# Forget-gate log-sigmoid chain moved to a token-major layout, with its matmul order and handshakes reworked, and the scalar engine's step order changed in the attention pipeline

A Trainium2 kernel in raw Bass, reviewed for correctness before it was run.

## The reference

~~~python
import jax, jax.numpy as jnp
from jax import lax
import numpy as np
D_MODEL = 1024
BATCH = 1
SEQ = 1024
DEPTH = 2
DEC_BATCH = 8
DEC_SEQ = 16
PAST_LEN = 128
CHUNK = 64
N_HEADS = 16
HEAD_DIM = D_MODEL // N_HEADS
N_A_LAYERS = DEPTH // 2
N_B_LAYERS = DEPTH - N_A_LAYERS
BAND_CHUNKS = 8
BAND_PAST = BAND_CHUNKS * CHUNK
REL_CLIP = 128
N_REL = 2 * REL_CLIP + 1
D_FF = ((8 * D_MODEL // 3 + 255) // 256) * 256
Q_BLOCK = 128
EPS = 1e-6
NEG_INF = -1e30
kernel_name = "fox_yoco_chunkband_stream_step"
def rms_norm(x, g):
    xf = x.astype(jnp.float32)
    y = xf * lax.rsqrt(jnp.mean(xf * xf, axis=-1, keepdims=True) + EPS)
    return (y * g.astype(jnp.float32)).astype(x.dtype)
def swiglu(x, w_gate_up, w_down):
    gate, up = jnp.split(x @ w_gate_up, 2, axis=-1)
    return (jax.nn.silu(gate) * up) @ w_down
def split_heads(t):
    return t.reshape(t.shape[0], t.shape[1], N_HEADS, HEAD_DIM)
def merge_heads(t):
    return t.reshape(t.shape[0], t.shape[1], D_MODEL)
def fox_project(h, w_in, b_f):
    proj = h @ w_in
    q, k, v, f = jnp.split(proj, [D_MODEL, 2 * D_MODEL, 3 * D_MODEL], axis=-1)
    logf = jax.nn.log_sigmoid((f + b_f).astype(jnp.float32))
    return split_heads(q), split_heads(k), split_heads(v), logf
def fox_attention_prompt(q, k, v, logf):
    bsz, s_len = q.shape[0], q.shape[1]
    scale = HEAD_DIM ** -0.5
    cum = jnp.transpose(jnp.cumsum(logf, axis=1), (0, 2, 1))
    key_pos = jnp.arange(s_len)
    def block(i):
        start = i * Q_BLOCK
        qb = lax.dynamic_slice_in_dim(q, start, Q_BLOCK, axis=1)
        cq = lax.dynamic_slice_in_dim(cum, start, Q_BLOCK, axis=2)
        s = jnp.einsum('bqhd,bkhd->bhqk', qb, k).astype(jnp.float32) * scale
        s = s + cq[..., :, None] - cum[..., None, :]
        qpos = start + jnp.arange(Q_BLOCK)
        s = jnp.where(key_pos[None, :] <= qpos[:, None], s, NEG_INF)
        p = jax.nn.softmax(s, axis=-1).astype(v.dtype)
        return jnp.einsum('bhqk,bkhd->bqhd', p, v)
    out = lax.map(block, jnp.arange(s_len // Q_BLOCK))
    return jnp.moveaxis(out, 0, 1).reshape(bsz, s_len, N_HEADS, HEAD_DIM)
def fox_attention_sample(q, k_all, v_all, logf_all, past):
    t_len = q.shape[1]
    scale = HEAD_DIM ** -0.5
    cum = jnp.transpose(jnp.cumsum(logf_all, axis=1), (0, 2, 1))
    s = jnp.einsum('bqhd,bkhd->bhqk', q, k_all).astype(jnp.float32) * scale
    s = s + cum[..., past:, None] - cum[..., None, :]
    qpos = past + jnp.arange(t_len)
    kpos = jnp.arange(k_all.shape[1])
    s = jnp.where(kpos[None, :] <= qpos[:, None], s, NEG_INF)
    p = jax.nn.softmax(s, axis=-1).astype(v_all.dtype)
    return jnp.einsum('bhqk,bkhd->bqhd', p, v_all)
def rel_index(dist):
    return jnp.clip(dist, -REL_CLIP, REL_CLIP) + REL_CLIP
def band_attention_prompt(q, k, v, rel_bias):
    bsz, s_len = q.shape[0], q.shape[1]
    scale = HEAD_DIM ** -0.5
    band = BAND_PAST + CHUNK
    pad = ((0, 0), (BAND_PAST, 0), (0, 0), (0, 0))
    kp = jnp.pad(k, pad)
    vp = jnp.pad(v, pad)
    qi = jnp.arange(CHUNK)
    kj = jnp.arange(band)
    bias = rel_bias[:, rel_index(qi[:, None] + BAND_PAST - kj[None, :])].astype(jnp.float32)
    def chunk(c):
        qs = lax.dynamic_slice_in_dim(q, c * CHUNK, CHUNK, axis=1)
        ks = lax.dynamic_slice_in_dim(kp, c * CHUNK, band, axis=1)
        vs = lax.dynamic_slice_in_dim(vp, c * CHUNK, band, axis=1)
        s = jnp.einsum('bqhd,bkhd->bhqk', qs, ks).astype(jnp.float32) * scale + bias
        key_pos = c * CHUNK - BAND_PAST + kj
        s = jnp.where((key_pos >= 0)[None, :], s, NEG_INF)
        p = jax.nn.softmax(s, axis=-1).astype(vs.dtype)
        return jnp.einsum('bhqk,bkhd->bqhd', p, vs)
    out = lax.map(chunk, jnp.arange(s_len // CHUNK))
    return jnp.moveaxis(out, 0, 1).reshape(bsz, s_len, N_HEADS, HEAD_DIM)
def band_attention_sample(q, k_all, v_all, rel_bias, past):
    t_len, l_len = q.shape[1], k_all.shape[1]
    w_len = l_len - t_len
    scale = HEAD_DIM ** -0.5
    qpos = past + jnp.arange(t_len)
    kpos = past - w_len + jnp.arange(l_len)
    qc = qpos // CHUNK
    kc = kpos // CHUNK
    mask = (kc[None, :] <= qc[:, None]) & (kc[None, :] >= qc[:, None] - BAND_CHUNKS)
    bias = rel_bias[:, rel_index(qpos[:, None] - kpos[None, :])].astype(jnp.float32)
    s = jnp.einsum('bqhd,bkhd->bhqk', q, k_all).astype(jnp.float32) * scale + bias
    s = jnp.where(mask, s, NEG_INF)
    p = jax.nn.softmax(s, axis=-1).astype(v_all.dtype)
    return jnp.einsum('bhqk,bkhd->bqhd', p, v_all)
def shared_kv(h, g_kv, w_kv):
    kb, vb = jnp.split(rms_norm(h, g_kv) @ w_kv, 2, axis=-1)
    return split_heads(kb), split_heads(vb)
def setup_inputs(seed: int = 0) -> dict:
    key = jax.random.key(seed)
    ks = jax.random.split(key, 24)
    f32 = jnp.float32
    d_in = D_MODEL ** -0.5
    b_len = min(BAND_PAST, PAST_LEN)
    nrm = lambda k, shape, s: jax.random.normal(k, shape, f32) * s
    return {
        "x_prompt": nrm(ks[0], (BATCH, SEQ, D_MODEL), 1.0),
        "x_sample": nrm(ks[1], (DEC_BATCH, DEC_SEQ, D_MODEL), 1.0),
        "cache_a_k": nrm(ks[2], (N_A_LAYERS, DEC_BATCH, PAST_LEN, N_HEADS, HEAD_DIM), 1.0),
        "cache_a_v": nrm(ks[3], (N_A_LAYERS, DEC_BATCH, PAST_LEN, N_HEADS, HEAD_DIM), 1.0),
        "cache_a_logf": jax.nn.log_sigmoid(3.0 + nrm(ks[4], (N_A_LAYERS, DEC_BATCH, PAST_LEN, N_HEADS), 1.0)),
        "cache_b_k": nrm(ks[5], (DEC_BATCH, b_len, N_HEADS, HEAD_DIM), 1.0),
        "cache_b_v": nrm(ks[6], (DEC_BATCH, b_len, N_HEADS, HEAD_DIM), 1.0),
        "g_attn": 1.0 + nrm(ks[7], (DEPTH, D_MODEL), 0.02),
        "w_a_in": nrm(ks[8], (N_A_LAYERS, D_MODEL, 3 * D_MODEL + N_HEADS), d_in),
        "b_a_f": 3.0 + nrm(ks[9], (N_A_LAYERS, N_HEADS), 0.5),
        "w_a_out": nrm(ks[10], (N_A_LAYERS, D_MODEL, D_MODEL), d_in),
        "w_b_q": nrm(ks[11], (N_B_LAYERS, D_MODEL, D_MODEL), d_in),
        "rel_bias": nrm(ks[12], (N_B_LAYERS, N_HEADS, N_REL), 0.5),
        "w_b_out": nrm(ks[13], (N_B_LAYERS, D_MODEL, D_MODEL), d_in),
        "g_kv": 1.0 + nrm(ks[14], (D_MODEL,), 0.02),
        "w_kv": nrm(ks[15], (D_MODEL, 2 * D_MODEL), d_in),
        "g_ffn": 1.0 + nrm(ks[16], (DEPTH, D_MODEL), 0.02),
        "w_gate_up": nrm(ks[17], (DEPTH, D_MODEL, 2 * D_FF), d_in),
        "w_down": nrm(ks[18], (DEPTH, D_FF, D_MODEL), D_FF ** -0.5),
        "g_final": 1.0 + nrm(ks[19], (D_MODEL,), 0.02),
    }
def reference(x_prompt, x_sample, cache_a_k, cache_a_v, cache_a_logf, cache_b_k, cache_b_v,
              g_attn, w_a_in, b_a_f, w_a_out, w_b_q, rel_bias, w_b_out, g_kv, w_kv,
              g_ffn, w_gate_up, w_down, g_final):
    past = cache_a_k.shape[2]
    h = x_prompt
    ak_p, av_p, alf_p = [], [], []
    kb_p = vb_p = None
    for l in range(DEPTH):
        if l < N_A_LAYERS:
            q, k, v, lf = fox_project(rms_norm(h, g_attn[l]), w_a_in[l], b_a_f[l])
            h = h + merge_heads(fox_attention_prompt(q, k, v, lf)) @ w_a_out[l]
            ak_p.append(k); av_p.append(v); alf_p.append(lf)
        else:
            j = l - N_A_LAYERS
            if j == 0:
                kb_p, vb_p = shared_kv(h, g_kv, w_kv)
            q = split_heads(rms_norm(h, g_attn[l]) @ w_b_q[j])
            h = h + merge_heads(band_attention_prompt(q, kb_p, vb_p, rel_bias[j])) @ w_b_out[j]
        h = h + swiglu(rms_norm(h, g_ffn[l]), w_gate_up[l], w_down[l])
    y_prompt = rms_norm(h, g_final)
    keep_p = min(BAND_PAST, kb_p.shape[1])
    new_b_k_p = kb_p[:, kb_p.shape[1] - keep_p:]
    new_b_v_p = vb_p[:, vb_p.shape[1] - keep_p:]
    h = x_sample
    ak_s, av_s, alf_s = [], [], []
    kb_all = vb_all = None
    for l in range(DEPTH):
        if l < N_A_LAYERS:
            q, k, v, lf = fox_project(rms_norm(h, g_attn[l]), w_a_in[l], b_a_f[l])
            k_all = jnp.concatenate([cache_a_k[l].astype(k.dtype), k], axis=1)
            v_all = jnp.concatenate([cache_a_v[l].astype(v.dtype), v], axis=1)
            lf_all = jnp.concatenate([cache_a_logf[l].astype(jnp.float32), lf], axis=1)
            h = h + merge_heads(fox_attention_sample(q, k_all, v_all, lf_all, past)) @ w_a_out[l]
            ak_s.append(k); av_s.append(v); alf_s.append(lf)
        else:
            j = l - N_A_LAYERS
            if j == 0:
                kb_new, vb_new = shared_kv(h, g_kv, w_kv)
                kb_all = jnp.concatenate([cache_b_k.astype(kb_new.dtype), kb_new], axis=1)
                vb_all = jnp.concatenate([cache_b_v.astype(vb_new.dtype), vb_new], axis=1)
            q = split_heads(rms_norm(h, g_attn[l]) @ w_b_q[j])
            h = h + merge_heads(band_attention_sample(q, kb_all, vb_all, rel_bias[j], past)) @ w_b_out[j]
        h = h + swiglu(rms_norm(h, g_ffn[l]), w_gate_up[l], w_down[l])
    y_sample = rms_norm(h, g_final)
    keep_s = cache_b_k.shape[1]
    new_b_k_s = kb_all[:, kb_all.shape[1] - keep_s:]
    new_b_v_s = vb_all[:, vb_all.shape[1] - keep_s:]
    return (y_prompt, y_sample,
            jnp.stack(ak_p, 0), jnp.stack(av_p, 0), jnp.stack(alf_p, 0), new_b_k_p, new_b_v_p,
            jnp.stack(ak_s, 0), jnp.stack(av_s, 0), jnp.stack(alf_s, 0), new_b_k_s, new_b_v_s)
_drawn_inputs = setup_inputs
def setup_inputs(seed=0):
    import zlib
    import numpy as np
    out = dict(_drawn_inputs(seed))
    spreads = {}
    factors = {'g_attn': 2.803, 'g_kv': 2.877, 'g_ffn': 2.837, 'g_final': 2.835}
    for name, (base, spread) in spreads.items():
        noise = np.random.default_rng([zlib.crc32(name.encode()), seed]).standard_normal(out[name].shape)
        drawn = base * np.exp(spread * noise) if base else spread * noise
        out[name] = __import__('jax').numpy.asarray(drawn.astype(out[name].dtype))
    for name, factor in factors.items():
        out[name] = (out[name] * factor).astype(out[name].dtype)
    return out
~~~

## The kernel before

This version passed the check below.

Parts that the change does not touch are left out, as marked.

~~~python
from contextlib import ExitStack
import concourse.bass as bass
from concourse import mybir
F32 = mybir.dt.float32
F32R = mybir.dt.float32r
ALU = mybir.AluOpType
ACT = mybir.ActivationFunctionType
P = 128
D = 1024
KC = D // P
HEADS = 16
HD = 64
PAIRS = HEADS // 2
QT = 8
NT = QT + 1
TOK = NT * P
STREAMS = 8
NEW = 16
CACHED = 128
KT = QT + STREAMS + 1
DFF = 2816
GW = 256
GROUPS = DFF // GW
GC = GW // P
PIECES = 4
WC = 512
EPS = 1e-6
NEG = -1e30
BIG = 3.0e38
SCALE = HD ** -0.5
BAND_TILES = 4
REL = 128
NREL = 2 * REL + 1
TOEP = (BAND_TILES + 1) * P + P
# ... lines 35 to 40 left out
class Phase:
    def __init__(self, nc, name):
        self.nc, self.name, self.ctx, self.sems = nc, name, ExitStack(), []
    def sem(self, what):
        self.sems.append(self.nc.alloc_semaphore(f"{self.name}_{what}"))
        return self.sems[-1]
    def sb(self, what, shape, dt=F32):
        return self.ctx.enter_context(self.nc.sbuf_tensor(f"{self.name}_{what}", shape, dt))
    def ps(self, what, shape):
        return self.ctx.enter_context(self.nc.psum_tensor(f"{self.name}_{what}", shape, F32))
# ... lines 51 to 71 left out
def stream_mask(pool, one, out, made):
# ... lines 73 to 75 left out
    for view, width, fill in ((one[:], NEW, 1.0), (out[:, 0:STREAMS * CACHED], CACHED, 0.0),
                              (out[:, STREAMS * CACHED:], NEW, 0.0)):
        view = view.rearrange("p (b k) -> p b k", b=STREAMS)
        pool.affine_select(out=view, in_=view, compare_op=ALU.not_equal, fill=fill, base=0,
                           pattern=[[-1, STREAMS], [0, width]], channel_multiplier=1).then_inc(made, 1)
class Norm:
    def __init__(self, ph, h, ident, half, xh, xl, ptr, x_in=None):
# ... lines 83 to 99 left out
    def rsqrt(self, pool, t):
        pool.wait_ge(self.squared, t + 1)
        pool.tensor_scalar(self.ms[:, t:t + 1], self.ss[:, t:t + 1], 1.0 / D, EPS,
                           ALU.mult, ALU.add).then_inc(self.mean_ready, 1)
        pool.wait_ge(self.mean_ready, t + 1)
        pool.tensor_tensor(out=self.rs[:, t:t + 1], in0=self.ms[:, t:t + 1], in1=self.half[:],
                           op=ALU.pow).then_inc(self.rs_ready, 1)
    def scaled(self, dve, t):
        dve.wait_ge(self.rs_ready, t + 1)
        if t >= 2:
            dve.wait_ge(self.turned, 2 * (t - 1))
        dve.tensor_scalar(self.xn[:, t % 2, :], self.h[:, t, :], self.rs[:, t:t + 1], None,
                          ALU.mult).then_inc(self.xn_ready, 1)
    def turn(self, pe, t):
        pe.wait_ge(self.xn_ready, t + 1)
        if t:
            pe.wait_ge(self.low_ready, 2 * t)
        for half in range(2):
            for j in range(4):
                c = 4 * half + j
                last = pe.transpose(self.ptr[:, half, j * P:(j + 1) * P],
                                    self.xn[:, t % 2, c * P:(c + 1) * P], self.ident[:])
            last.then_inc(self.turned, 1)
    def views(self, half, t):
        cols = slice(t * P, (t + 1) * P)
        src = self.ptr[:, half, :].rearrange("p (c n) -> p c n", c=4)
        return self.xh[:, 4 * half:4 * half + 4, cols], self.xl[:, 4 * half:4 * half + 4, cols], src
    def high(self, act, t):
        for half in range(2):
            xh, _, src = self.views(half, t)
            act.wait_ge(self.turned, 2 * t + half + 1)
            act.activation(xh, src, ACT.Copy).then_inc(self.high_ready, 1)
    def low(self, dve, t):
        for half in range(2):
            xh, xl, src = self.views(half, t)
            dve.wait_ge(self.high_ready, 2 * t + half + 1)
            dve.tensor_tensor(xl, src, f32(xh), ALU.subtract).then_inc(self.low_ready, 1)
    def ready(self, pe, t):
        pe.wait_ge(self.low_ready, 2 * t + 2)
class Turned:
# ... lines 140 to 152 left out
    def fetch(self, sp, t):
        if t >= 2:
            sp.wait_ge(self.low_ready, t - 1)
        sp.dma_start(self.raw[:, t % 2], self.src[:, t * P:(t + 1) * P].rearrange("(c p) n -> p c n", p=P)
                     ).then_inc(self.loaded[t % 2], 16)
    def high(self, act, t):
        act.wait_ge(self.loaded[t % 2], 16 * (t // 2 + 1))
        act.activation(self.xh[:, :, t * P:(t + 1) * P], self.raw[:, t % 2], ACT.Copy).then_inc(self.high_ready, 1)
    def low(self, dve, t):
        dve.wait_ge(self.high_ready, t + 1)
        dve.tensor_tensor(self.xl[:, :, t * P:(t + 1) * P], self.raw[:, t % 2],
                          f32(self.xh[:, :, t * P:(t + 1) * P]), ALU.subtract).then_inc(self.low_ready, 1)
    def ready(self, pe, t):
        pe.wait_ge(self.low_ready, t + 1)
def split_high(act, high, raw, gain, c):
    if gain is None:
        return act.activation(high, raw, ACT.Copy)
    return act.activation(high, raw, ACT.Copy, scale=gain[:, c:c + 1])
def split_low(dve, low, raw, high, gain, c):
    if gain is None:
        return dve.tensor_tensor(low, raw, f32(high), ALU.subtract)
# ... lines 174 to 181 left out
def dense_block(nc, name, h, ident, half, w_of, kinds, gain_of=lambda n: None, turned_src=None,
# ... lines 183 to 185 left out
    NS, NTS, NCS = 3, 3, 2
# ... lines 187 to 207 left out
    with Phase(nc, name) as ph:
        xh = ph.sb("xh", [P, KC, TOK], F32R)
        xl = ph.sb("xl", [P, KC, TOK], F32R)
        with Phase(nc, name + "w") as pw:
# ... lines 212 to 275 left out
            def empty(eng, ck, t):
# ... lines 277 to 289 left out
                else:
                    part = h[:, t, n * WC:(n + 1) * WC]
                    eng.tensor_tensor(part, acc[:, t % 3, :], part, ALU.add).then_inc(acc_used, 1)
            def turn_tile(pe, ck, t):
                before = ck.before["turns"][0]
# ... lines 295 to 299 left out
            def turned_high(act, ck, t):
                before = ck.before["turns"][0]
                wait(act, t_done, before + t + 1)
                wait_turned_slot(act, ck, t)
                act.activation(th[:, t % NTS, :].bitcast(F32R), kt[:], ACT.Copy).then_inc(th_done, 1)
            def wait_turned_slot(eng, ck, t):
                before = ck.before["turned"][t % NTS]
# ... lines 307 to 311 left out
            def turned_low(dve, ck, t):
                before = ck.before["turns"][0]
                wait(dve, th_done, before + t + 1)
                dve.tensor_tensor(tl[:, t % NTS, :].bitcast(F32R), kt[:], th[:, t % NTS, :],
                                  ALU.subtract).then_inc(tl_done, 1)
            def turn_cached(pe, ck, t):
                before = ck.before["cturns"][0]
# ... lines 319 to 324 left out
            def cached_high(act, ck, t):
# ... lines 326 to 329 left out
                wait(act, c_stored[t % NCS], 16 * (before + here))
                act.activation(ch[:, t % NCS, :].bitcast(F32R), ct[:], ACT.Copy).then_inc(ch_done, 1)
            def cached_low(dve, ck, t):
                before = ck.before["cturns"][0]
                wait(dve, ch_done, before + t + 1)
                dve.tensor_tensor(cl[:, t % NCS, :].bitcast(F32R), ct[:], ch[:, t % NCS, :],
                                  ALU.subtract).then_inc(cl_done, 1)
            def turned_before(ck):
                return ck.n > 0 and kinds[ck.n - 1] in ("q", "k")
# ... lines 339 to 351 left out
            with nc.Block() as block:
                @block.sync
                def _(sp):
# ... lines 355 to 412 left out
                    if turning:
                        for i in range(NTS):
                            sp.wait_ge(t_stored[i], 16 * totals["turned"][i])
                    if "k" in kinds:
                        for i in range(NCS):
# ... lines 418 to 423 left out
                def _(act):
# ... lines 425 to 427 left out
                    def chunk(ck):
                        first = ck.n == 0
                        for t in range(NT):
                            if first:
                                if t:
                                    src.high(act, t)
                                if t + 2 < NT:
                                    src.squares(act, t + 2)
# ... lines 436 to 479 left out
                        first = ck.n == 0
                        for t in range(NT):
                            if first:
                                if t == 0:
                                    src.turn(pe, 0)
                                if t + 1 < NT:
                                    src.turn(pe, t + 1)
                                src.ready(pe, t)
                            multiply(pe, ck.n, t)
                            if first and storing:
                                if t:
                                    after_tile(pe, ck, t - 1, turn_tile, turn_cached)
                                if t == NT - 1:
                                    after_tile(pe, ck, t, turn_tile, turn_cached)
                            elif storing:
                                after_tile(pe, ck, t, turn_tile, turn_cached)
                    chunks_of(pe, chunk)
                    leftover(pe, turn_tile)
        if gate:
            gate(xh, xl)
def gate_block(nc, xh, xl, ident, gain, wf_ap, bf_ap, clf_ap, lf_p, lf_s, negcum, cq):
    with Phase(nc, "gate") as ph:
        wraw = ph.sb("wraw", [P, KC, HEADS])
        wh = ph.sb("wh", [P, KC, HEADS], F32R)
        wl = ph.sb("wl", [P, KC, HEADS], F32R)
        bf = ph.sb("bf", [HEADS, 1])
        clf = ph.sb("clf", [P, STREAMS, HEADS])
        tri = ph.sb("tri", [P, P])
        trib = ph.sb("trib", [P, P])
        z = ph.sb("z", [HEADS, TOK])
        u = ph.sb("u", [HEADS, TOK])
        w = ph.sb("w", [HEADS, TOK])
        e = ph.sb("e", [HEADS, TOK])
        lf = ph.sb("lf", [P, NT, HEADS])
        cum = ph.sb("cum", [HEADS, KT * P])
        ncum = ph.sb("ncum", [HEADS, KT * P])
        pf = ph.ps("pf", [P, 3, WC])
        pc = ph.ps("pc", [P, 5, WC])
        loaded, split, made = ph.sem("loaded"), ph.sem("split"), ph.sem("made")
        f_ready, chain, lnd = ph.sem("f_ready"), ph.sem("chain"), ph.sem("lnd")
        turned, lf_ready, summed, cq_turned, cq_ready = (ph.sem(s) for s in
            ("turned", "lf_ready", "summed", "cq_turned", "cq_ready"))
        stored = ph.sem("stored")
        spans = [(0, WC), (WC, WC), (2 * WC, TOK - 2 * WC)]
        with nc.Block() as block:
            @block.sync
            def _(sp):
                with nc.allow_non_contiguous_dma("small"):
                    sp.dma_start(wraw[:], wf_ap.rearrange("(c p) n -> p c n", p=P)).then_inc(loaded, 16)
                    sp.dma_start(bf[:], bf_ap.rearrange("(h o) -> h o", o=1)).then_inc(loaded, 16)
                    sp.dma_start(clf[:], clf_ap.rearrange("b k h -> k b h")).then_inc(loaded, 16)
                    sp.wait_ge(lf_ready, 1)
                    sp.dma_start(lf_p.rearrange("(t p) h -> p t h", p=P), lf[:, 0:QT, :]).then_inc(stored, 16)
                    sp.dma_start(lf_s, lf[:, QT, :]).then_inc(stored, 16)
                    sp.wait_ge(chain, 7 + QT + 3)
                    sp.dma_start(negcum, ncum[:]).then_inc(stored, 16)
                    sp.wait_ge(stored, 48)
            @block.gpsimd
            def _(pool):
                pool.memset(tri[:], 1.0).then_inc(made, 1)
                pool.wait_ge(made, 1)
                pool.affine_select(out=tri[:], in_=tri[:], compare_op=ALU.is_ge, fill=0.0, base=0,
                                   pattern=[[1, P]], channel_multiplier=-1).then_inc(made, 1)
                pool.wait_ge(made, 2)
                pool.affine_select(out=trib[:].rearrange("p (b n) -> p b n", b=STREAMS),
                                   in_=tri[:].rearrange("p (b n) -> p b n", b=STREAMS),
                                   compare_op=ALU.is_ge, fill=0.0, base=0,
                                   pattern=[[-NEW, STREAMS], [0, NEW]], channel_multiplier=1).then_inc(made, 1)
            @block.scalar
            def _(act):
                act.wait_ge(split, 1)
                act.activation(wh[:], wraw[:], ACT.Copy).then_inc(split, 1)
                act.wait_ge(chain, 2)
                act.activation(u[:], u[:], ACT.Exp, scale=-1.0).then_inc(lnd, 1)
                act.wait_ge(chain, 3)
                act.activation(w[:], w[:], ACT.Ln).then_inc(lnd, 1)
                act.wait_ge(turned, 1)
                act.activation(lf[:], pf[:, 0, 0:NT * HEADS].rearrange("p (t h) -> p t h", t=NT),
                               ACT.Copy).then_inc(lf_ready, 1)
                act.wait_ge(cq_turned, 1)
                act.activation(cq[:], pf[:, 1, 0:NT * HEADS].rearrange("p (t h) -> p t h", t=NT),
                               ACT.Copy).then_inc(cq_ready, 1)
            @block.vector
            def _(dve):
                steps = [0]
                def link(ins):
                    steps[0] += 1
                    ins.then_inc(chain, 1)
                    dve.wait_ge(chain, steps[0])
                dve.wait_ge(loaded, 48)
                dve.tensor_tensor(wraw[:], wraw[:], gain.rearrange("p (c o) -> p c o", o=1)
                                  .to_broadcast([P, KC, HEADS]), ALU.mult).then_inc(split, 1)
                dve.wait_ge(split, 2)
                dve.tensor_tensor(wl[:], wraw[:], f32(wh[:]), ALU.subtract).then_inc(split, 1)
                dve.wait_ge(f_ready, 1)
                link(dve.tensor_scalar(z[:], pf[0:HEADS, :, :].rearrange("p a n -> p (a n)")[:, 0:TOK],
                                       bf[:, 0:1], None, ALU.add))
                link(dve.scalar_tensor_tensor(u[:], z[:], -1.0, z[:], ALU.mult, ALU.max))
                dve.wait_ge(lnd, 1)
                link(dve.tensor_scalar(w[:], u[:], 1.0, None, ALU.add))
                link(dve.tensor_scalar(e[:], u[:], 1.0, None, ALU.add))
                link(dve.scalar_tensor_tensor(e[:], e[:], 1.0, u[:], ALU.subtract, ALU.subtract))
                dve.wait_ge(lnd, 2)
                link(dve.scalar_tensor_tensor(z[:], z[:], 0.0, w[:], ALU.min, ALU.subtract))
                link(dve.tensor_tensor(z[:], z[:], e[:], ALU.add))
                dve.wait_ge(summed, 1)
                for t in range(QT):
                    cols = slice(t * P, (t + 1) * P)
                    src = pc[0:HEADS, t // 4, (t % 4) * P:(t % 4 + 1) * P]
                    if t == 0:
                        link(dve.tensor_copy(cum[:, cols], src))
                    else:
                        link(dve.tensor_scalar(cum[:, cols], src, cum[:, t * P - 1:t * P], None, ALU.add))
                link(dve.tensor_copy(cum[:, QT * P:(KT - 1) * P],
                                     pc[0:HEADS, 2:4, :].rearrange("p a n -> p (a n)")))
                past = cum[:, QT * P:(KT - 1) * P].rearrange("p (b k) -> p b k", b=STREAMS)
                link(dve.tensor_tensor(cum[:, (KT - 1) * P:].rearrange("p (b n) -> p b n", b=STREAMS),
                                       pc[0:HEADS, 4, 0:P].rearrange("p (b n) -> p b n", b=STREAMS),
                                       past[:, :, CACHED - 1:CACHED].to_broadcast([HEADS, STREAMS, NEW]), ALU.add))
                link(dve.tensor_scalar(ncum[:], cum[:], -1.0, None, ALU.mult))
            @block.tensor
            def _(pe):
                pe.wait_ge(split, 3)
                for s, (at, width) in enumerate(spans):
                    for c in range(KC):
                        last = product(pe, pf[0:HEADS, s, 0:width], wh[:, c, :], wl[:, c, :],
                                       xh[:, c, at:at + width], xl[:, c, at:at + width], c == 0, c == KC - 1)
                last.then_inc(f_ready, 1)
                pe.wait_ge(chain, 7)
                for t in range(NT):
                    last = pe.transpose(pf[:, 0, t * HEADS:(t + 1) * HEADS], z[:, t * P:(t + 1) * P],
                                        ident[0:HEADS, 0:HEADS])
                last.then_inc(turned, 1)
                pe.wait_ge(made, 3)
                pe.wait_ge(lf_ready, 1)
                for t in range(QT):
                    pe.matmul(pc[0:HEADS, t // 4, (t % 4) * P:(t % 4 + 1) * P], lf[:, t, :], tri[:],
                              start=True, stop=True)
                for b in range(STREAMS):
                    pe.matmul(pc[0:HEADS, 2 + b // 4, (b % 4) * P:(b % 4 + 1) * P], clf[:, b, :], tri[:],
                              start=True, stop=True)
                pe.matmul(pc[0:HEADS, 4, 0:P], lf[:, QT, :], trib[:], start=True, stop=True).then_inc(summed, 1)
                pe.wait_ge(chain, 7 + QT + 2)
                for t in range(NT):
                    at = t * P if t < QT else (KT - 1) * P
                    last = pe.transpose(pf[:, 1, t * HEADS:(t + 1) * HEADS], cum[:, at:at + P],
                                        ident[0:HEADS, 0:HEADS])
                last.then_inc(cq_turned, 1)
def attention_block(nc, name, ident, ks_d, qh_d, ql_d, v_parts, out_d, cq=None, negcum=None, toep=None):
    fox = negcum is not None
    S = QT
    def width(i):
        return STREAMS + 1 if i == S else (i + 1 if fox else min(i, BAND_TILES) + 1)
    def first_key(i):
        return QT if i == S else i + 1 - width(i)
    by_turns = list(range(QT))
    order = [(0, S)] + [(0, i) for i in by_turns] + [(1, by_turns[0]), (1, S)] + [(1, i) for i in by_turns[1:]]
    U = len(order)
    groups = []
    for hh in (0, 1):
        groups += [(hh, (S,))] + [(hh, (i, i + 1)) for i in by_turns[0::2]]
    G = len(groups)
    GH = G // 2
    last_unit = [max(order.index((hh, i)) for i in tiles) for hh, tiles in groups]
    group_of = {(hh, i): g for g, (hh, tiles) in enumerate(groups) for i in tiles}
    last_of_head = [max(n for n, (hh, _) in enumerate(order) if hh == x) for x in (0, 1)]
    first_of_head = [min(n for n, (hh, _) in enumerate(order) if hh == x) for x in (0, 1)]
    rounds_of, r = [], 0
    for hh, i in order:
        mine = [(j, min(4, width(i) - j)) for j in range(0, width(i), 4)]
        rounds_of.append((r, mine))
        r += len(mine)
    R = r
    TB = 3
    SMALL = 6
    VSLICES = [(0, 6), (6, 12), (12, KT)]
    NV = len(VSLICES)
# ... lines 657 to 661 left out
    MAX, EXP, NORM, TURN, FIRST, OTHERS, VALUES, OUT = 1, 2, 3, 4, 4, 5, 6, 7
    wide = (STREAMS + 1) * P
    fives = U % 4
    slot_of = [x for run in [4] * ((U - 5 * fives) // 4) + [5] * fives for x in range(run)]
# ... lines 666 to 677 left out
    with Phase(nc, name) as ph:
        vraw = ph.sb("vraw", [P, KT, P])
        ks = [ph.sb(f"ks{i}", [P, KT * P], F32R) for i in range(2)]
        vs = [ph.sb(f"vs{i}", [P, KT, P], F32R) for i in range(2)]
        qh = [ph.sb(f"qh{i}", [P, TOK], F32R) for i in range(2)]
        ql = [ph.sb(f"ql{i}", [P, TOK], F32R) for i in range(2)]
        group_wide = 2 * P * (QT if fox else BAND_TILES + 2)
        pth = ph.sb("pth", [P, 2, group_wide], F32R)
# ... lines 686 to 692 left out
        half_out = ph.sb("half_out", [HD, 2 * P])
        att = ph.sb("att", [P, TOK])
        own_raw = ph.sb("own_raw", [P, P])
        own = ph.sb("own", [P, P], F32R)
# ... lines 697 to 769 left out
        with nc.Block() as block:
# ... lines 771 to 808 left out
            def _(pool):
                def values_low(p, step):
                    if step - 1 in vslice_at:
# ... lines 812 to 815 left out
                        pool.tensor_tensor(out=vs[hh][:, k0:k1, HD:P], in0=vraw[:, k0:k1, hh * HD:(hh + 1) * HD],
                                           in1=f32(vs[hh][:, k0:k1, 0:HD]), op=ALU.subtract).then_inc(vl_done, 1)
                def diagonal(p, hh):
                    pool.wait_ge(b_loaded[hh], (p + 1) * 16)
# ... lines 820 to 828 left out
                def unit_bias(p, n):
# ... lines 830 to 833 left out
                    if i == S:
                        pool.tensor_scalar(slot[:, 0:wide], ncb[hh][:, QT * P:], cqs[:, i:i + 1], 1.0,
                                           ALU.add, ALU.mult).then_inc(samp_chain, 1)
                        pool.wait_ge(samp_chain, 2 * p + hh + 1)
                        settle(pool)
# ... lines 839 to 841 left out
                    else:
                        if i:
                            pool.tensor_scalar(slot[:, 0:i * P], ncb[hh][:, 0:i * P], cqs[:, i:i + 1], 1.0,
                                               ALU.add, ALU.mult)
                        pool.tensor_scalar(slot[:, i * P:(i + 1) * P], diag[:, i, :], cqs[:, i:i + 1], 1.0,
                                           ALU.add, ALU.mult).then_inc(bias_done, 1)
                def band_bias(p, hh):
                    pool.wait_ge(b_loaded[hh], (p + 1) * 32)
                    wait(pool, max_done, (p - 1) * U + last_of_head[hh] + 1)
                    settle(pool)
                    for cols, base, mult in ((slice(TOEP - P - HD, TOEP - P), -HD, 1), (slice(0, HD), HD - 1, -1)):
                        last = pool.affine_select(out=toe[hh][:, cols], in_=toe[hh][:, cols], compare_op=ALU.is_ge,
                                                  fill=NEG, base=base, pattern=[[0, HD]], channel_multiplier=mult)
                    last.then_inc(bias_done, 1)
                def normalise(p, n):
# ... lines 857 to 859 left out
                    pool.tensor_scalar(pr[s][:, 0:w], pr[s][:, 0:w], inv[:, m:m + 1], 1.0,
                                       ALU.mult, ALU.mult).then_inc(norm_done, 1)
                stream_mask(pool, own_raw, pr[0], mask_made)
                def fox_pair(p, last=False):
# ... lines 864 to 881 left out
                with pool.Fori(1, PAIRS - 1) as p:
                    pair(p)
                pair(PAIRS - 1, last=True)
            @block.scalar
            def _(act):
                def high(p, first, step, part):
                    for n, pp in stage_units(p, first, step, part):
                        for r, cnt, g, hi, _ in splits(n, part):
                            act.wait_ge(t_done, pp * R + r + 1)
                            wait(act, pv_done, pp * G + through_before(g))
                            act.activation(hi, tp[:, r % TB, 0:cnt * P].rearrange("p (k q) -> p k q", q=P),
                                           ACT.Copy).then_inc(th_done, 1)
                def values_high(p, step):
                    if step in vslice_at:
                        hh, k = vslice_at[step]
                        k0, k1 = VSLICES[k]
                        if (hh, k) == (0, 0):
                            act.wait_ge(v_loaded, (p + 1) * 16 * len(v_parts))
                        if k == 0:
                            wait(act, pv_done, (p - 1) * G + (hh + 1) * GH)
                        act.activation(vs[hh][:, k0:k1, 0:HD], vraw[:, k0:k1, hh * HD:(hh + 1) * HD], ACT.Copy
                                       ).then_inc(vh_done, 1)
                def spread(p, step):
                    for hh in range(2):
                        if step != samples[hh]:
                            continue
                        act.wait_ge(b_loaded[hh], (p + 1) * 32)
                        wait(act, max_done, (p - 1) * U + samples[hh] + 1)
                        for at, k0, k1 in ((0, 0, CACHED), (STREAMS * CACHED, CACHED, CACHED + NEW)):
                            last = act.activation(
                                bs[hh][:, at:at + STREAMS * (k1 - k0)].rearrange("p (b k) -> p b k", b=STREAMS),
                                toes[hh][:, k0:k1].rearrange("p (o k) -> p o k", o=1)
                                .to_broadcast([P, STREAMS, k1 - k0]), ACT.Copy)
                        last.then_inc(spread_done, 1)
                def steps(p, rng, first):
                    for step in rng:
                        for n, pp in stage_units(p, first, step, EXP):
                            w, s, m = width(order[n][1]) * P, slot_of[n], n % SMALL
                            act.wait_ge(max_done, pp * U + n + 1)
                            act.activation(pr[s][:, 0:w], pr[s][:, 0:w], ACT.Exp, bias=mneg[:, m:m + 1],
                                           scale=-1.0, accum_out=rowsum[:, m:m + 1]).then_inc(exp_done, 1)
                        high(p, first, step, OTHERS)
                        for g, pp in groups_at(p, first, step, out_step):
                            w = P * len(groups[g][1])
                            act.wait_ge(pv_done, pp * G + g + 1)
                            wait(act, o_done, pp * G + g)
                            act.activation(half_out[:, 0:w], op[HD:P, 0:w], ACT.Copy).then_inc(half_done, 1)
                        high(p, first, step, FIRST)
                        values_high(p, step)
                        if not fox:
                            spread(p, step)
                act.wait_ge(mask_made, 5)
                act.activation(own[:], own_raw[:], ACT.Copy).then_inc(mask_ready, 1)
                act.activation(others[:], pr[0][:], ACT.Copy).then_inc(mask_ready, 1)
                pairs_loop(act, steps)
            @block.vector
            def _(dve):
                def low(p, first, step, part):
                    for n, pp in stage_units(p, first, step, part):
                        for r, cnt, g, hi, lo in splits(n, part):
                            dve.wait_ge(th_done, pp * R + r + 1)
                            dve.tensor_tensor(lo, tp[:, r % TB, 0:cnt * P].rearrange("p (k q) -> p k q", q=P),
                                              f32(hi), ALU.subtract).then_inc(tl_done, 1)
                def steps(p, rng, first):
                    for step in rng:
                        for n, pp in stage_units(p, first, step, NORM):
                            w, s, m = width(order[n][1]) * P, slot_of[n], n % SMALL
                            dve.wait_ge(exp_done, pp * U + n + 1)
                            dve.reciprocal(inv[:, m:m + 1], rowsum[:, m:m + 1]).then_inc(inv_done, 1)
                            if fox:
                                dve.wait_ge(inv_done, pp * U + n + 1)
                                dve.tensor_scalar(pr[s][:, 0:w], pr[s][:, 0:w], inv[:, m:m + 1], None,
                                                  ALU.mult).then_inc(norm_done, 1)
                        low(p, first, step, OTHERS)
                        for n, pp in stage_units(p, first, step, MAX):
                            hh, i = order[n]
# ... lines 958 to 968 left out
                            dve.tensor_tensor_reduce(out=pr[s][:, 0:w], in0=scores[n % 2][:, 0:w], in1=b,
                                                     scale=-1.0, scalar=BIG, op0=ALU.add, op1=ALU.min,
                                                     accum_out=mneg[:, m:m + 1]).then_inc(max_done, 1)
                        for g, pp in groups_at(p, first, step, out_step):
# ... lines 973 to 977 left out
                            dve.tensor_tensor(att[hh * HD:(hh + 1) * HD, tiles[0] * P:tiles[0] * P + w],
                                              op[0:HD, 0:w], half_out[:, 0:w], ALU.add).then_inc(o_done, 1)
                        low(p, first, step, FIRST)
                pairs_loop(dve, steps)
            @block.tensor
            def _(pe):
                def score(p, n):
# ... lines 985 to 992 left out
                    for j in range(0, width(i), 4):
                        cnt = min(4, width(i) - j)
                        keys = slice((first_key(i) + j) * P, (first_key(i) + j + cnt) * P)
                        out = scores[n % 2][:, j * P:(j + cnt) * P]
                        pe.matmul(out, qh[hh][:, q], ks[hh][:, keys], start=True, stop=False)
                        last = pe.matmul(out, ql[hh][:, q], ks[hh][:, keys], start=False, stop=i != S)
                        if i == S:
# ... lines 1000 to 1049 left out
class Distances:
# ... lines 1051 to 1056 left out
    def sync(self, sp):
# ... lines 1058 to 1062 left out
        for b in range(STREAMS):
            sp.dma_start(self.toep[1][:, b * NEW:(b + 1) * NEW, :],
                         slid(self.line, 4 * P - 1, NEW, CACHED + NEW)).then_inc(self.bias_stored, 16)
        sp.wait_ge(self.bias_stored, 16 * (1 + STREAMS))
    def act(self, act):
        far = TOEP - NREL
        act.wait_ge(self.loaded, 16)
        act.activation(self.row[:, far:], self.rb[:, ::-1], ACT.Copy).then_inc(self.made, 1)
        act.activation(self.row[:, 0:far], self.rb[:, NREL - 1:NREL].to_broadcast([HEADS, far]), ACT.Copy
                       ).then_inc(self.made, 1)
class Final:
# ... lines 1074 to 1085 left out
    def rsqrt(self, pool, t):
        n = self.norm
        pool.wait_ge(n.squared, NT + t + 1)
        pool.tensor_scalar(n.ms[:, t:t + 1], n.ss[:, t:t + 1], 1.0 / D, EPS,
                           ALU.mult, ALU.add).then_inc(n.mean_ready, 1)
        pool.wait_ge(n.mean_ready, NT + t + 1)
        pool.tensor_tensor(out=n.rs[:, t:t + 1], in0=n.ms[:, t:t + 1], in1=n.half[:],
                           op=ALU.pow).then_inc(n.rs_ready, 1)
    def scaled(self, dve, t):
# ... lines 1095 to 1099 left out
        dve.scalar_tensor_tensor(self.norm.xn[:, t % 2, :], self.h[:, t, :], self.norm.rs[:, t:t + 1], self.g[:],
                                 ALU.mult, ALU.mult).then_inc(self.y_ready, 1)
    def store(self, sp, t):
        sp.wait_ge(self.y_ready, t + 1)
# ... lines 1104 to 1107 left out
def ffn_block(nc, name, h, ident, half, gain, wgu, wdn, final=None, aside=None):
    with Phase(nc, name) as ph:
# ... lines 1110 to 1136 left out
        DS = GC * D // WC
# ... lines 1138 to 1162 left out
        def split_dn_high(act, g):
# ... lines 1164 to 1166 left out
            for s in range(DS):
                act.activation(piece(dh, s), piece(draw, s), ACT.Copy).then_inc(dh_ready, 1)
        def split_dn_low(dve, g):
            for s in range(DS):
                dve.wait_ge(dh_ready, DS * g + s + 1)
                dve.tensor_tensor(piece(dl, s), piece(draw, s), f32(piece(dh, s)),
                                  ALU.subtract).then_inc(dl_ready, 1)
        def up(pe, g, t):
            k = NT * g + t
# ... lines 1176 to 1213 left out
        def hidden(dve, g, t):
            k = NT * g + t
            dve.wait_ge(gate_ready, k + 1)
            if not (is_first(g) and t == 0):
                dve.wait_ge(hid_turned, k)
            dve.tensor_tensor(hid[:], gu[:, t % 2, GW:2 * GW], gate[:], ALU.mult).then_inc(hid_ready, 1)
        def hid_high(act, g, t):
            k = NT * g + t
            act.wait_ge(hid_turned, k + 1)
            if not (is_first(g) and t == 0):
                act.wait_ge(dn_ready, k)
            act.activation(hidh[:].rearrange("p c n -> p (c n)"), tps[:, 0:GW], ACT.Copy).then_inc(hidh_ready, 1)
        def hid_low(dve, g, t):
            dve.wait_ge(hidh_ready, NT * g + t + 1)
            dve.tensor_tensor(hidl[:].rearrange("p c n -> p (c n)"), tps[:, 0:GW],
                              f32(hidh[:].rearrange("p c n -> p (c n)")), ALU.subtract).then_inc(hidl_ready, 1)
        def residual(dve, g, t):
            dve.wait_ge(dn_ready, NT * g + t + 1)
            dve.tensor_tensor(h[:, t, :], dn[:].rearrange("p a n -> p (a n)"), h[:, t, :],
                              ALU.add).then_inc(dn_used, 1)
        with nc.Block() as block:
            @block.sync
# ... lines 1236 to 1351 left out
def build(nc, a, o):
# ... lines 1353 to 1365 left out
    def scratch(name, shape):
        return nc.dram_tensor(name, shape, F32, kind="Internal").ap()
# ... lines 1368 to 1374 left out
    def weights(w, at=0):
        v = w.rearrange("(c p) n -> p c n", p=P)
        return lambda n: v[:, :, bass.ds(n * WC + at, WC)]
    def turned_stores(kind, i, t, high, low):
        if kind == "q":
            to = [(qh_d, u * HD, t, high) for u in range(2)] + [(ql_d, u * HD, t, low) for u in range(2)]
        else:
            to = split_to(high, low, t)
        return place(i, to)
    def split_to(high, low, t):
        return [(ks_d, 0, t, high), (ks_d, HD, t, low)]
    def place(i, to):
# ... lines 1387 to 1393 left out
        return out
    def cached_stores(i, b, high, low):
        return place(i, split_to(high, low, QT + b))
    def new_key_tile(kind, t):
        return KT - 1 if kind == "k" and t == QT else t
    def fox_turned(kind, i, t, high, low):
        return turned_stores(kind, i, new_key_tile(kind, t), high, low)
    def fox_stage(kind, i, t, s):
# ... lines 1402 to 1467 left out
OUTPUTS = [(1, 1024, 1024), (8, 16, 1024), (1, 1, 1024, 16, 64), (1, 1, 1024, 16, 64), (1, 1, 1024, 16),
           (1, 512, 16, 64), (1, 512, 16, 64), (1, 8, 16, 16, 64), (1, 8, 16, 16, 64), (1, 8, 16, 16),
           (8, 128, 16, 64), (8, 128, 16, 64)]
INPUTS = ["x_prompt", "x_sample", "cache_a_k", "cache_a_v", "cache_a_logf", "cache_b_k", "cache_b_v", "g_attn",
          "w_a_in", "b_a_f", "w_a_out", "w_b_q", "rel_bias", "w_b_out", "g_kv", "w_kv", "g_ffn", "w_gate_up",
          "w_down", "g_final"]
def kernel(**inputs):
# ... lines 1475 to 1479 left out
    for name in INPUTS:
        x = np.ascontiguousarray(inputs[name])
        arrays[f"in_{name}"] = x
        aps[name] = nc.dram_tensor(f"in_{name}", x.shape, F32, kind="ExternalInput").ap()
    outs = [nc.dram_tensor(f"out_{i}", s, F32, kind="ExternalOutput").ap() for i, s in enumerate(OUTPUTS)]
# ... lines 1485 to 1488 left out
~~~

## The change

In the gate phase, the biased gate logits are transposed first, so that the log-sigmoid chain runs on a 128-partition by 144-column tile instead of 16 partitions by 1152 columns. The last vector step then writes `lf` directly, which removes the scalar engine's copy out of PSUM and the `lf_ready` handshake. The cumulative sums of the cached gates no longer wait for the new gates, so the tensor engine does them while the chain runs. In attention, the scalar engine copies the remaining transposed probability rounds before it starts the newer unit's exponential, so the older unit moves on sooner.

~~~diff
--- before.py
+++ after.py
@@ -506,20 +506,17 @@
         clf = ph.sb("clf", [P, STREAMS, HEADS])
         tri = ph.sb("tri", [P, P])
         trib = ph.sb("trib", [P, P])
         z = ph.sb("z", [HEADS, TOK])
-        u = ph.sb("u", [HEADS, TOK])
-        w = ph.sb("w", [HEADS, TOK])
-        e = ph.sb("e", [HEADS, TOK])
+        zt, u, w, e = (ph.sb(n, [P, NT * HEADS]) for n in ("zt", "u", "w", "e"))
         lf = ph.sb("lf", [P, NT, HEADS])
         cum = ph.sb("cum", [HEADS, KT * P])
         ncum = ph.sb("ncum", [HEADS, KT * P])
         pf = ph.ps("pf", [P, 3, WC])
         pc = ph.ps("pc", [P, 5, WC])
         loaded, split, made = ph.sem("loaded"), ph.sem("split"), ph.sem("made")
-        f_ready, chain, lnd = ph.sem("f_ready"), ph.sem("chain"), ph.sem("lnd")
-        turned, lf_ready, summed, cq_turned, cq_ready = (ph.sem(s) for s in
-            ("turned", "lf_ready", "summed", "cq_turned", "cq_ready"))
+        f_ready, biased, chain, lnd = ph.sem("f_ready"), ph.sem("biased"), ph.sem("chain"), ph.sem("lnd")
+        turned, summed, cq_turned, cq_ready = (ph.sem(s) for s in ("turned", "summed", "cq_turned", "cq_ready"))
         stored = ph.sem("stored")
         spans = [(0, WC), (WC, WC), (2 * WC, TOK - 2 * WC)]
         with nc.Block() as block:
             @block.sync
@@ -527,9 +524,9 @@
                 with nc.allow_non_contiguous_dma("small"):
                     sp.dma_start(wraw[:], wf_ap.rearrange("(c p) n -> p c n", p=P)).then_inc(loaded, 16)
                     sp.dma_start(bf[:], bf_ap.rearrange("(h o) -> h o", o=1)).then_inc(loaded, 16)
                     sp.dma_start(clf[:], clf_ap.rearrange("b k h -> k b h")).then_inc(loaded, 16)
-                    sp.wait_ge(lf_ready, 1)
+                    sp.wait_ge(chain, 7)
                     sp.dma_start(lf_p.rearrange("(t p) h -> p t h", p=P), lf[:, 0:QT, :]).then_inc(stored, 16)
                     sp.dma_start(lf_s, lf[:, QT, :]).then_inc(stored, 16)
                     sp.wait_ge(chain, 7 + QT + 3)
                     sp.dma_start(negcum, ncum[:]).then_inc(stored, 16)
@@ -552,11 +549,8 @@
                 act.wait_ge(chain, 2)
                 act.activation(u[:], u[:], ACT.Exp, scale=-1.0).then_inc(lnd, 1)
                 act.wait_ge(chain, 3)
                 act.activation(w[:], w[:], ACT.Ln).then_inc(lnd, 1)
-                act.wait_ge(turned, 1)
-                act.activation(lf[:], pf[:, 0, 0:NT * HEADS].rearrange("p (t h) -> p t h", t=NT),
-                               ACT.Copy).then_inc(lf_ready, 1)
                 act.wait_ge(cq_turned, 1)
                 act.activation(cq[:], pf[:, 1, 0:NT * HEADS].rearrange("p (t h) -> p t h", t=NT),
                                ACT.Copy).then_inc(cq_ready, 1)
             @block.vector
@@ -571,18 +565,20 @@
                                   .to_broadcast([P, KC, HEADS]), ALU.mult).then_inc(split, 1)
                 dve.wait_ge(split, 2)
                 dve.tensor_tensor(wl[:], wraw[:], f32(wh[:]), ALU.subtract).then_inc(split, 1)
                 dve.wait_ge(f_ready, 1)
-                link(dve.tensor_scalar(z[:], pf[0:HEADS, :, :].rearrange("p a n -> p (a n)")[:, 0:TOK],
-                                       bf[:, 0:1], None, ALU.add))
-                link(dve.scalar_tensor_tensor(u[:], z[:], -1.0, z[:], ALU.mult, ALU.max))
+                dve.tensor_scalar(z[:], pf[0:HEADS, :, :].rearrange("p a n -> p (a n)")[:, 0:TOK],
+                                  bf[:, 0:1], None, ALU.add).then_inc(biased, 1)
+                dve.wait_ge(turned, 1)
+                link(dve.tensor_copy(zt[:], pf[:, 0, 0:NT * HEADS]))
+                link(dve.scalar_tensor_tensor(u[:], zt[:], -1.0, zt[:], ALU.mult, ALU.max))
                 dve.wait_ge(lnd, 1)
                 link(dve.tensor_scalar(w[:], u[:], 1.0, None, ALU.add))
                 link(dve.tensor_scalar(e[:], u[:], 1.0, None, ALU.add))
                 link(dve.scalar_tensor_tensor(e[:], e[:], 1.0, u[:], ALU.subtract, ALU.subtract))
                 dve.wait_ge(lnd, 2)
-                link(dve.scalar_tensor_tensor(z[:], z[:], 0.0, w[:], ALU.min, ALU.subtract))
-                link(dve.tensor_tensor(z[:], z[:], e[:], ALU.add))
+                link(dve.scalar_tensor_tensor(zt[:], zt[:], 0.0, w[:], ALU.min, ALU.subtract))
+                link(dve.tensor_tensor(lf[:].rearrange("p t h -> p (t h)"), zt[:], e[:], ALU.add))
                 dve.wait_ge(summed, 1)
                 for t in range(QT):
                     cols = slice(t * P, (t + 1) * P)
                     src = pc[0:HEADS, t // 4, (t % 4) * P:(t % 4 + 1) * P]
@@ -604,20 +600,20 @@
                     for c in range(KC):
                         last = product(pe, pf[0:HEADS, s, 0:width], wh[:, c, :], wl[:, c, :],
                                        xh[:, c, at:at + width], xl[:, c, at:at + width], c == 0, c == KC - 1)
                 last.then_inc(f_ready, 1)
-                pe.wait_ge(chain, 7)
+                pe.wait_ge(biased, 1)
                 for t in range(NT):
                     last = pe.transpose(pf[:, 0, t * HEADS:(t + 1) * HEADS], z[:, t * P:(t + 1) * P],
                                         ident[0:HEADS, 0:HEADS])
                 last.then_inc(turned, 1)
                 pe.wait_ge(made, 3)
-                pe.wait_ge(lf_ready, 1)
+                for b in range(STREAMS):
+                    pe.matmul(pc[0:HEADS, 2 + b // 4, (b % 4) * P:(b % 4 + 1) * P], clf[:, b, :], tri[:],
+                              start=True, stop=True)
+                pe.wait_ge(chain, 7)
                 for t in range(QT):
                     pe.matmul(pc[0:HEADS, t // 4, (t % 4) * P:(t % 4 + 1) * P], lf[:, t, :], tri[:],
-                              start=True, stop=True)
-                for b in range(STREAMS):
-                    pe.matmul(pc[0:HEADS, 2 + b // 4, (b % 4) * P:(b % 4 + 1) * P], clf[:, b, :], tri[:],
                               start=True, stop=True)
                 pe.matmul(pc[0:HEADS, 4, 0:P], lf[:, QT, :], trib[:], start=True, stop=True).then_inc(summed, 1)
                 pe.wait_ge(chain, 7 + QT + 2)
                 for t in range(NT):
@@ -914,14 +910,14 @@
                                 .to_broadcast([P, STREAMS, k1 - k0]), ACT.Copy)
                         last.then_inc(spread_done, 1)
                 def steps(p, rng, first):
                     for step in rng:
+                        high(p, first, step, OTHERS)
                         for n, pp in stage_units(p, first, step, EXP):
                             w, s, m = width(order[n][1]) * P, slot_of[n], n % SMALL
                             act.wait_ge(max_done, pp * U + n + 1)
                             act.activation(pr[s][:, 0:w], pr[s][:, 0:w], ACT.Exp, bias=mneg[:, m:m + 1],
                                            scale=-1.0, accum_out=rowsum[:, m:m + 1]).then_inc(exp_done, 1)
-                        high(p, first, step, OTHERS)
                         for g, pp in groups_at(p, first, step, out_step):
                             w = P * len(groups[g][1])
                             act.wait_ge(pv_done, pp * G + g + 1)
                             wait(act, o_done, pp * G + g)
~~~

## The check

The check is the build for the chip, then a run in the instruction-level simulator with its race detector on. The run must end, and the outputs must be finite and agree with the reference within bounds. The ways it can end:

A. it passes
B. a data race: two accesses to the same memory (SBUF, PSUM or DRAM) that nothing orders, a PSUM bank conflict among them
C. a semaphore race: a wait that different increments can meet, or an increment or clear that is not ordered with a wait and can change what the wait sees
D. deadlock or hang: instructions wait on each other for ever, whether the build finds the cycle, the simulator stops, or the run times out
E. NaN or inf turns up in an output or on the way
F. wrong values: finite, but they differ from the reference by more than the check allows
G. a read of memory that was never written or still holds another tile's data, or an access out of bounds
H. the build refuses the kernel: no space, an operand or instruction that the hardware rules do not allow, or a check of the builder such as low-precision accumulation
I. the chip stops the program with an error

## The review, before the run

**Attention: `high(p, first, step, OTHERS)` ahead of EXP.** This place deserves the least trust, because the helper definitions and the PE step order are left out.

With EXP = 2 and OTHERS = 5, step s now copies unit s-5 and then exponentiates unit s-2.

- Deadlock: a new cycle needs `t_done` of unit s-5's later rounds to depend on EXP(s-2).
  - The visible consumer of `exp_done` is DVE's NORM. It takes unit s-2 at DVE step s+1.
  - DVE has by then passed `low(p, first, step, OTHERS)` for unit s-5 at step s, which waits `th_done` and hence that same `t_done`. Such a dependence would already have hung the old order.
  - Looking backwards, the turn of unit s-5 needs `norm_done`, from DVE work that waits for EXP(s-5) at ACT step s-3. It also needs `tp` slots three rounds back, at the latest low OTHERS(s-6) at DVE step s-1. Neither reaches EXP(s-2).
- `pv_done`: FIRST of the same unit ran one step earlier on the same engine and waited for the same group's bound. The moved wait is already met.
- Round order: OTHERS(s-5) still precedes FIRST(s-4), so `th_done` counts rounds in the order that `pp * R + r + 1` expects.
- Lost ordering: OTHERS no longer follows `max_done` of s-2.
  - It reads only `tp`, guarded by `t_done`, and writes only the high split, guarded by `pv_done`.
  - The low split no longer implies EXP(s-2). The next DVE work is MAX(s-1), on another `pr` slot. Its `mneg` column was last used by unit s-7, since SMALL = 6.
  - NORM(s-2) waits on `exp_done` explicitly.
- PSUM: EXP works in SBUF, and each `tp` round has its own bank, so moving the two adds no bank overlap. The `half_out` copy still comes after both.

**Gate: PSUM `pf`.** DVE reads all three banks for the bias and increments `biased` on that instruction. PE does `pe.wait_ge(biased, 1)` before transposing into bank 0. DVE waits `turned` before `tensor_copy(zt[:], pf[:, 0, 0:NT * HEADS])`. PE is by then writing `pc` banks 2 and 3, and bank 1 is written only after chain 17. Following the Trainium skill's PSUM page, which forbids two engines in one bank and quadrant at once, every shared bank is ordered by a completion increment.

**Gate: `chain` counts.** The links are zt 1, u 2, w 3, e 4, e 5, zt 6, lf 7. ACT's waits at 2 and 3 still name u and w. SP and PE wait 7 for `lf`. Eight prompt tiles, the cached copy and the new-token add reach 17, which matches `7 + QT + 2`. `ncum` makes 18, which matches `7 + QT + 3`. Only DVE increments `chain`, and it waits after each link, so no wait is ambiguous.

**Gate: in-place buffers.** `u` is rewritten by Exp after chain 2, and DVE waits `lnd` 1. `w` is rewritten by Ln after chain 3, and DVE waits `lnd` 2. `z` is never overwritten, so PE reads it safely.

**Gate: early cached matmuls.** `clf` is covered by `loaded` 48, then `split` 1 to 3, then PE's wait on `split` 3. `tri` is covered by `made` 3. The matmuls use banks separate from the `lf` products, and each is a single start/stop group. `summed` sits on the last matmul, so it still covers them all.

**Shapes and coverage.** Nine transposes of [16,128] fill [128,144]. `lf` flattened as `(t h)` has the same column order. All 1152 columns of `z` are written. The new tiles need less SBUF than the three they replace.

**Deadlock in the gate.** f_ready, biased, turned, chain 2, lnd 1, chain 3, lnd 2, chain 7, summed, chain 17 and cq_turned form a straight line. No reference to `lf_ready` remains. `stored` totals 48, as waited.

**Numerics.** The same formula runs elementwise, and the fp32 transpose moves from after it to before it. The correction term `e` is unchanged.

Chances: A 0.93, B 0.02, C 0.01, D 0.02, E 0.003, F 0.007, G 0.003, H 0.005, I 0.002.
Forecast: A

## The result

The version passed the check.

## Why

The pass agrees with what the printed code orders.

**Attention order.** In step s the scalar engine now copies the later rounds of unit s-5 before the exponential of unit s-2.
- The copy's guards moved with it: `act.wait_ge(t_done, pp * R + r + 1)` covers the source, and the `pv_done` wait in `high` covers the destination.
- The round sequence is unchanged, because OTHERS of s-5 still precedes FIRST of s-4. `th_done` therefore counts rounds as `low` expects.
- The `half_out` copy still follows both blocks, so both waits still precede it.

No cycle shows in the printed lines. On the vector engine, `dve.wait_ge(exp_done, pp * U + n + 1)` for unit s-2 stands in step s+1. The `low` of s-5 stands earlier, in step s. If the turn of s-5 had needed vector work that waits for the exponential of s-2, the old order would have stopped too.

A reverse order on the vector engine, NORM of s-2 ahead of `low` of s-5, would have removed that argument (not run).

**Early tiles.** MAX of unit s-1 may now run before EXP of s-2. Its `pr` slot differs: with U = 18 the slots run 0-3, 0-3, 0-4, 0-4, so neighbours never share one. Its `mneg` column repeats only after six units, and NORM of s-3 has already waited for a later exponential than that of s-7.

**PSUM bank 0 in the gate.** Four steps use it in turn, each released by a completion increment:
- The products end in `f_ready`.
- The bias read ends in `.then_inc(biased, 1)`.
- The transposes follow `pe.wait_ge(biased, 1)` and end in `turned`.
- `link(dve.tensor_copy(zt[:], pf[:, 0, 0:NT * HEADS]))` follows `dve.wait_ge(turned, 1)`.

A tensor-engine wait on nothing later than `f_ready` would have let the transposes write bank 0 while the bias was still being read (not run).

**The count in `chain`.** The bias moved to its own semaphore and the `zt` copy took its place as link 1, so the links up to `lf` are still seven. Eight prompt tiles, the cached copy, the new-token add and `ncum` bring 15, 16, 17 and 18, which match the waits.

Had the bias stayed a `link`, every number would have shifted by one. `act.wait_ge(chain, 2)` would then have released Exp after the `zt` copy, before `u` was written. `pe.wait_ge(chain, 7)` would have been met one link before `lf` was complete (not run).

**Early cached products.** They need `clf`, covered by `split` 3 behind `loaded` 48, and `tri`, covered by `made` 3. They fill `pc` banks 2 and 3 while the vector engine copies `zt` out of `pf` and runs the chain in SBUF. `summed` stayed on the last product, the one into bank 4. On the last cached product, it would have let the vector engine read prompt sums not yet computed (not run).

**Numbers.** The formula is applied element by element, so turning its input instead of its result keeps each value in its place. Nine [16,128] transposes fill the 144 columns in the `(t h)` order that `lf` flattens to.

**Not settled.** The tensor engine's step order, the helpers `stage_units` and `splits`, the slot waits before MAX, the declaration of `tp` and the first lines of gpsimd's `normalise` are left out. For those only the pass speaks. It does not say which waits are needed, how close the outputs came to the bounds, or whether anything became faster.

## On a chip

The Trainium skill's page "ScalarE: Activation LUTs" says that Exp is evaluated from a table and is measurably off from exact fp32. Nothing shown says how the simulator evaluates Exp and Ln, so the gate's values on a chip stay open. No chip run and no timing is shown.

## The review in hindsight

The forecast was right. Two steps decided it: recounting the links ("zt 1, u 2, w 3, e 4, e 5, zt 6, lf 7") against every wait on `chain`, and placing NORM of s-2 behind `low` of s-5 on the vector engine, which shuts out the visible cycle. It also named the attention reorder as the least certain place, which fits how much of it is left out.

At least two sentences claim more than the printed lines show. The clause "each `tp` round has its own bank" has no declaration behind it. Only the index `r % TB` and the width of at most 512 columns are visible. That `pr` lies in SBUF can be supported, since gpsimd works on it and cannot reach PSUM.

The clause "the turn of unit s-5 needs `norm_done`, from DVE work" describes only the branch under `if fox:`, and the tensor engine's wait for it is itself left out. In the band layer gpsimd's `normalise` increments `norm_done`. The cycle argument then needs that function to wait for the vector engine's `inv_done`, and its first lines are left out. Neither gap changes the forecast.

## What to carry to other kernels

When a chain that counts its steps in one semaphore gains or loses an instruction, recount every wait on it across all engines. A step given its own semaphore, as the bias was here, can keep the old numbers valid. When two blocks on one engine swap places, check three things: whether the one now first can depend on the one now second, which other engines' work is released earlier, and whether that work reuses a slot still being read. Where one PSUM bank is reused in place, look for a completion increment at each change of engine, since the Trainium skill's page "PSUM — Partial Sum Buffer" says the hardware does not arbitrate.
